# A change to a kernel

A Trainium2 kernel in Tile. Each change is traced through the code before it is run; then its result is given, and at the end why.

## The inputs

From the reference program:

~~~python
D_MODEL = 1024
BATCH = 1
SEQ = 512
DEPTH = 1
CHUNK = 64
QBLK = 128
N_MIXERS = 4
N_MEM = 256
ATT_HEADS = 16
ATT_HD = D_MODEL // ATT_HEADS
ML_HEADS = 4
ML_DK = D_MODEL // 2 // ML_HEADS
ML_DV = D_MODEL // ML_HEADS
GLA_HEADS = 4
GLA_DK = D_MODEL // 2 // GLA_HEADS
GLA_DV = D_MODEL // GLA_HEADS
GLA_RANK = 16
GLA_TAU = 16.0
XA_HEADS = 4
XA_HD = D_MODEL // XA_HEADS
D_FF = 2816
CONV_W = 3
DN_ALPHA = (2.0 * DEPTH) ** 0.25
DN_BETA = (8.0 * DEPTH) ** -0.25
LN_EPS = 1e-5
RMS_EPS = 1e-6
FOX_F_BIAS = 2.0
ML_F_BIAS = 3.0
SB_IN = 3 * D_MODEL
FOX_IN = 3 * D_MODEL + ATT_HEADS
ML_WIDTHS = [ML_HEADS * ML_DK, ML_HEADS * ML_DK, ML_HEADS * ML_DV, ML_HEADS * ML_DV, ML_HEADS, ML_HEADS]
GLA_WIDTHS = [GLA_HEADS * GLA_DK, GLA_HEADS * GLA_DK, GLA_HEADS * GLA_DV, GLA_HEADS * GLA_DV, GLA_RANK]
F32 = jnp.float32
HEAD_A = 64
N_HEADS_A = 8
C_A = N_HEADS_A * HEAD_A
R_DECAY = 64
R_ICLR = 64
R_VRES = 32
GN_EPS = HEAD_A * 1e-5
C_B = 512
C_C = 512
N_POOL_GROUPS = 4
def setup_inputs(seed=0):
    out = dict(first_inputs(seed))
    for name, value in second_inputs(seed + 1).items():
        if name != "x":
            out[name + "_2"] = value
    return out
def setup_inputs(seed=0):
    import zlib
    import numpy as np
    out = dict(_drawn_inputs(seed))
    spreads = {}
    factors = {'ffn_conv_b': 4.148,
     'rwkv_w_up_2': 28.766,
     'rwkv_a0_2': 4.333,
     'rwkv_k_k_2': 13.595,
     'rwkv_gn_b_2': 7.606,
     'rwkv_k_a_2': 2.693}
    for name, (base, spread) in spreads.items():
        noise = np.random.default_rng([zlib.crc32(name.encode()), seed]).standard_normal(out[name].shape)
        drawn = base * np.exp(spread * noise) if base else spread * noise
        out[name] = __import__('jax').numpy.asarray(drawn.astype(out[name].dtype))
    for name, factor in factors.items():
        out[name] = (out[name] * factor).astype(out[name].dtype)
    return out
~~~

## The kernel

This version passes the check below. Parts that the changes do not touch are left out, as marked.

~~~python
import math
from contextlib import ExitStack
import concourse.bass as bass
import concourse.tile as tile
from concourse import mybir
from concourse._compat import with_exitstack
from concourse.masks import make_identity
F32 = mybir.dt.float32
F32R = mybir.dt.float32r
I32 = mybir.dt.int32
AF = mybir.ActivationFunctionType
ALU = mybir.AluOpType
PSUM = bass.MemoryType.PSUM
P = 128
S = 512
D = 1024
KC = D // P
NT = S // P
M = 256
HD = 64
NPAIR = 8
FF = 2816
NF = FF // P
ALPHA = 2.0 ** 0.25
LN_EPS = 1e-5
RMS_EPS = 1e-6
MAGIC = 0x5F3759DF
COLS = {}
_at = 0
for _n, _w in (("ffw0", 2 * NF), ("ffw1", 2 * NF), ("ffw2", 2 * NF), ("ffb", 2 * NF), ("mu", 17), ("w0", 4), ("a0", 4),
               ("k_k", 4), ("k_a", 4), ("r_k", 4), ("gn_w", 4), ("gn_b", 4), ("cw0", 4), ("cw1", 4), ("cw2", 4),
# ... lines 32 to 34 left out
C0 = float(math.exp(-0.5))
GN_EPS = 64e-5
def f32(ap):
    return ap.bitcast(F32)
class Split:
    def __init__(self, hi, lo):
        self.hi, self.lo = hi, lo
@with_exitstack
def model_kernel(ctx: ExitStack, tc: tile.TileContext, a: dict, out: bass.AP, dbg: dict):
    nc = tc.nc
    stop = dbg.get("stop")
    V, G, A, T = nc.vector, nc.gpsimd, nc.scalar, nc.tensor
    ctx.enter_context(tc.manual_schedule())
    const = ctx.enter_context(tc.tile_pool(name="const", bufs=1))
    wp = ctx.enter_context(tc.tile_pool(name="wp", bufs=1))
    big = ctx.enter_context(tc.tile_pool(name="big", bufs=1))
    sm = ctx.enter_context(tc.tile_pool(name="sm", bufs=1))
    psp = ctx.enter_context(tc.tile_pool(name="psp", bufs=1, space=PSUM))
    ALLS = slice(None)
    tok = lambda t: slice(t * P, (t + 1) * P)
    rows = lambda c: slice(32 * c, 32 * c + 32)
    hrow = lambda e: slice(HD * e, HD * e + HD)
    c3 = lambda x: x.rearrange("p (c t) -> p c t", t=32)
    def bank(tag, name, shape=None):
        return psp.tile(shape or [P, S], F32, tag=tag, bufs={"g": 3, "a": 2, "b": 2, "c": 1}[tag], name=name)
    def bigt(name, shape, dt=F32R):
        return big.tile(shape, dt, tag="B", bufs=5, name=name)
    def big_split(name, shape):
        return Split(bigt(name + "h", shape), bigt(name + "l", shape))
# ... lines 64 to 72 stand in the diff
            return False
        raws[i] = wp.tile([P, 1024], F32, tag="wr", bufs=RAW, name="wr")
        nc.sync.dma_start(raws[i], units[i])
        loaded[0] += 1
# ... lines 77 to 89 stand in the diff
    def w_take():
        i = taken[0]
        taken[0] += 1
        while i not in ready:
            w_load()
            if not w_conv():
                assert i in ready, "no room for the weights"
        return ready.pop(i)
    def w_done(n=1):
# ... lines 99 to 105 stand in the diff
        return Split(w.hi.rearrange("p (k n) -> p k n", k=k, n=n), w.lo.rearrange("p (k n) -> p k n", k=k, n=n))
    back = []
    clock = [0]
    QUANT = dbg.get("quant", 1700)
    def tick():
        pump()
        for b in list(back):
            if b[1] > 0:
                b[1] -= 1
                continue
            try:
                b[1] = (next(b[0]) or 1) - 1
            except StopIteration:
# ... lines 119 to 124 stand in the diff
    def mm(ps, l, r, start, stop):
        T.matmul(ps, l, r, start=start, stop=stop)
        clock[0] += max(r.shape[-1], 256) / 2.4
        if clock[0] >= QUANT:
            clock[0] = 0
            return True
        return False
    def mm3(ps, pairs, start=True, stop=True, ticks=True):
        n = len(pairs)
        for z in range(3):
            for j, (l, r) in enumerate(pairs):
                due = mm(ps, (l.hi, l.hi, l.lo)[z], (r.hi, r.lo, r.hi)[z], start=start and z == 0 and j == 0,
                         stop=stop and z == 2 and j == n - 1)
                if due and ticks:
                    tick()
    def split_from(ps, hi, lo):
        A.copy(hi, ps)
        V.tensor_tensor(lo, ps, f32(hi), ALU.subtract)
    def split_to(x, hi, lo):
        A.copy(hi, x)
        G.tensor_tensor(lo, x, f32(hi), ALU.subtract)
        return Split(hi, lo)
    def gemm_T(ps, w, x, t0=0, t1=S):
        wv = view(w, KC, P)
        mm3(ps, [(sub(wv, ALLS, k), sub(x, ALLS, k, slice(t0, t1))) for k in range(KC)])
    def chunk(x, n=S, tag="g"):
        ps = bank(tag, "ps_chunk")
        gemm_T(ps[:, 0:n], w_take(), x, 0, n)
        w_done()
        return ps
    def chunks_by_halves(tags, x, between):
        pss = [bank(t, "ps_lead") for t in tags]
        ws = [w_take() for _ in tags]
        for h in range(2):
            for c, (ps, w) in enumerate(zip(pss, ws)):
                gemm_T(ps[:, h * 256:(h + 1) * 256], w, x, h * 256, (h + 1) * 256)
                if h == 0:
                    between(c)
                else:
                    w_done()
# ... lines 165 to 183 stand in the diff
        return colp[:, o:o + n]
    def row_param(make, src, name):
        t = make(name, [P, D])
# ... lines 187 to 204 stand in the diff
    merge_units = lambda n: [u for d in range(0, 8, 2)
                             for u in (a["w_in"][41 + 8 * n + d], a["w_br"][n, d // 2], a["w_in"][42 + 8 * n + d])]
    units += merge_units(1)
    units += [a["w_in"][4 * n + p] for p in (2, 3) for n in range(3)]
    units += [a["w_in"][c + i] for i in range(4) for c in (33, 37)]
# ... lines 210 to 216 stand in the diff
    at_ctx = ExitStack()
    at = at_ctx.enter_context(tc.tile_pool(name="at", bufs=1))
    def att(tag, bufs, name, shape=None, dt=F32):
        return at.tile(shape or [P, S], dt, tag=tag, bufs=bufs, name=name)
    def load_x(k):
        x_raw[k] = att("w", 5, "xr")
        nc.scalar.dma_start(x_raw[k], a["xT"][k])
    def conv_x(k):
# ... lines 225 to 230 stand in the diff
    w_load()
    w_load()
    conv_x(0)
    w_conv()
    for k in range(1, KC):
        if k + 3 < KC:
            load_x(k + 3)
        conv_x(k)
        if k == 3:
            w_conv()
    colp = const.tile([P, a["cols"].shape[1]], F32, name="colp")
    nc.scalar.dma_start(colp, a["cols"])
    ident = const.tile([P, P], F32, name="ident")
    make_identity(nc, ident)
    masks = at.tile([P, 3, S], F32, name="masks")
    G.memset(masks, 0.0)
    for m, o in [(0, 0), (0, 384), (1, 384), (2, 128), (2, 384)]:
        G.affine_select(out=masks[:, m, o:o + P], in_=masks[:, m, o:o + P], pattern=[[-1, P]],
                        compare_op=ALU.is_gt, fill=1.0, base=0, channel_multiplier=1)
    def gemm_qk():
        ps = chunk(xT)
        r = Split(att("qk", 8, "qkh", dt=F32R), att("qk", 8, "qkl", dt=F32R))
        split_from(ps, r.hi, r.lo)
        return r
    vws = []
    def gemm_v(vs, t):
        if not vws:
            vws.extend(view(w_take(), 4, 256) for _ in range(2))
        ps = bank("g", "ps_v", [P, 2, 2, HD])
        mm3(ps.rearrange("p a b d -> p (a b d)"),
            [(sub(xT, ALLS, k, tok(t)), sub(vws[k // 4], ALLS, k % 4)) for k in range(KC)])
        if t == NT - 1:
            vws.clear()
            w_done(2)
        v = att("v", 8, "v", [P, 2, 4, HD], F32R)
        A.copy(v[:, :, 0::3, :], ps)
        V.tensor_tensor(v[:, :, 1:3, :], ps, f32(v[:, :, 0::3, :]), ALU.subtract)
        vs.append(v)
    def attention(hp, q, k, vs):
        w, wT = {}, {}
        def scores(ps, e, i, o):
            n = (i + 1) * P
            mm3(ps[:, o:o + n], [(sub(q, hrow(e), tok(i)), sub(k, hrow(e), slice(0, n)))], ticks=False)
        def weights_of(pss, m):
            keep = att("keep", 2, "keep")
            n = S // len(pss)
            for j, ps in enumerate(pss):
                A.activation(keep[:, j * n:(j + 1) * n], ps[:, 0:n], AF.Sigmoid, scale=-0.125)
# ... lines 279 to 281 left out
            G.tensor_tensor(t[:, 0:S - 1], r[:, 1:S], r[:, 0:S - 1], ALU.subtract)
            zero = {0: t[:, 127:512:384], 1: t[:, 511:512], 2: t[:, 255:512:256]}[m]
            G.memset(zero, 0.0)
            return t
        def group(parts):
            ps = bank("b", "ps_t", [P, 4, P])
            s = Split(att("wth", 5, "wth", dt=F32R), att("wtl", 5, "wtl", dt=F32R))
            for n, (e, i, j) in enumerate(parts):
                src, o = w[e, i]
                T.transpose(ps[:, n], src[:, o + j * P:o + (j + 1) * P], ident)
                wT.setdefault((e, j), (s, n))
            split_from(ps.rearrange("p a b -> p (a b)"), s.hi, s.lo)
        pss = [bank("a", "ps_s") for _ in range(2)]
        for e in range(2):
            scores(pss[e], e, 1, 0)
        t = weights_of(pss, 2)
        w[0, 1], w[1, 1] = (t, 0), (t, 256)
        yield
        for e in range(2):
            ps = bank("a", "ps_s")
# ... lines 302 to 305 left out
            yield
            ps = bank("a", "ps_s")
            scores(ps, e, 3, 0)
            w[e, 3] = (weights_of([ps], 1), 0)
            yield
        def values(e):
            ps = bank("c", "ps_o")
            for j in range(4):
                s, n = wT[e, j]
                wid = (4 - j) * P
                lhs = vs[j][:, hp % 2, 2 * e:2 * e + 2, :].rearrange("p a d -> p (a d)")
                for z, part in enumerate((s.hi, s.lo)):
                    T.matmul(ps[:, j * P:S], lhs, part[:, n * P:n * P + wid],
                             start=(j == 0 and z == 0), stop=(j == 3 and z == 1))
            own, oth = hrow(e), hrow(1 - e)
            A.copy(tmp[own], ps[oth])
            V.tensor_tensor(y[own], ps[own], tmp[own], ALU.add)
        group([(0, i, 0) for i in range(4)])
        group([(0, 1, 1), (0, 2, 1), (0, 3, 1), (0, 3, 3)])
        yield
        group([(0, 2, 2), (0, 3, 2), (1, 2, 2), (1, 3, 2)])
        yield
        group([(1, i, 0) for i in range(4)])
        group([(1, 1, 1), (1, 2, 1), (1, 3, 1), (1, 3, 3)])
        y, tmp = att("y", 1, "y"), att("yt", 1, "yt")
        yield
        values(0)
        yield
        values(1)
        split_to(y, yT.hi[:, hp], yT.lo[:, hp])
    vs = {0: [], 1: [], 2: [], 3: []}
    for hp in range(NPAIR):
        if hp and hp % 2 == 0:
            for t in (2, 3):
                gemm_v(vs[hp // 2], t)
        q = gemm_qk()
        k = gemm_qk()
        if hp == 0:
            for t in range(NT):
                gemm_v(vs[0], t)
        elif hp % 2 and hp < 7:
            for t in (0, 1):
# ... lines 348 to 353 stand in the diff
        nc.scalar.dma_start(m_raw[i], a["memT"][2 * i:2 * i + 2].rearrange("k p m -> p k m"))
    memT = bigt("memT", [P, 2, KC, M])
    memT = Split(memT[:, 0], memT[:, 1])
    for i in range(4):
        A.copy(memT.hi[:, 2 * i:2 * i + 2], m_raw[i])
        V.tensor_tensor(memT.lo[:, 2 * i:2 * i + 2], m_raw[i], f32(memT.hi[:, 2 * i:2 * i + 2]), ALU.subtract)
    kT = bigt("kT", [P, 2, KC, M])
    kT = Split(kT[:, 0], kT[:, 1])
    for c in range(KC):
        ps = chunk(memT, M)
        split_from(ps[:, 0:M], kT.hi[:, c], kT.lo[:, c])
    drain()
    def dump(tiles):
        for k, t in enumerate(tiles):
            nc.sync.dma_start(out[k], t)
    if stop == "y1":
        for k in range(NPAIR):
            t = att("keep", 2, "dbg")
            V.tensor_tensor(t, f32(yT.hi[:, k]), f32(yT.lo[:, k]), ALU.add)
# ... lines 373 to 376 left out
    hres = bigt("hres", [P, NT, D], F32)
    for t in range(NT):
        nc.scalar.dma_start(hres[:, t], a["x"][t])
    stats = {}
    def half(t, n):
        return hres[:, t, n * 512:(n + 1) * 512]
    def row_stats(t, n):
        if n == 0:
            stats[t] = sm.tile([P, 2, 6], F32, tag="bn", bufs=4, name="bn")
        V.bn_stats(stats[t][:, n], half(t, n))
    def add_residual(ps, t, n, scale=ALPHA):
        if scale is None:
            V.tensor_tensor(half(t, n), half(t, n), ps, ALU.add)
        else:
            V.scalar_tensor_tensor(half(t, n), half(t, n), scale, ps, ALU.mult, ALU.add)
    def moments(t):
        mv = sm.tile([P, 2], F32, tag="mv", bufs=4, name="mv")
        V.bn_aggr(mv, stats[t])
        return mv
    def layer_norm(pool, t, g, b):
        mv = moments(t)
        rs = rsqrt(mv[:, 1:2], LN_EPS)
# ... lines 399 to 454 stand in the diff
        pss = [bank("g", "ps_v2") for _ in range(2)]
        for k in range(KC):
            for m in range(2):
# ... lines 458 to 465 stand in the diff
    if stop == "h1":
        dump([hres[:, t] for t in range(NT)])
        xa_ctx.close()
        return
    qT = big_split("qT", [P, KC, S])
    oT = {}
    def memory_head(h):
        pT = Split(four("pTh", [P, 2, S], F32R), four("pTl", [P, 2, S], F32R))
        prs = []
        for t0 in (0, 2):
            ps = bank("a", "ps_z", [P, 2, M])
            for u in range(2):
                mm3(ps[:, u], [(sub(qT, ALLS, 2 * h + c, tok(t0 + u)), sub(kT, ALLS, 2 * h + c)) for c in range(2)],
                    ticks=False)
            mx, nm, sums, ri = (sm.tile([P, 2], F32, tag=n, bufs=4, name=n) for n in ("mx", "nm", "sums", "ri"))
            V.reduce_max(mx, ps, mybir.AxisListType.X)
            V.tensor_scalar(nm, mx, -1.0 / 16, None, ALU.mult)
            e = xa.tile([P, 2, M], F32, tag="e", bufs=2, name="e")
            for u in range(2):
                A.activation(e[:, u], ps[:, u], AF.Exp, scale=1.0 / 16, bias=nm[:, u:u + 1], accum_out=sums[:, u:u + 1])
            V.reciprocal(ri, sums)
            for u in range(2):
                G.tensor_scalar(e[:, u], e[:, u], ri[:, u:u + 1], None, ALU.mult)
            prs.append(e)
            yield
        for t0, pr in zip((0, 2), prs):
            ps = bank("b", "ps_pT", [P, 2, 2, P])
            for u in range(2):
                for m in range(2):
                    T.transpose(ps[:, m, u], pr[:, u, m * P:(m + 1) * P], ident)
            d = (ALLS, ALLS, slice(t0 * P, (t0 + 2) * P))
            split_from(ps.rearrange("p m u t -> p m (u t)"), pT.hi[d], pT.lo[d])
            yield
        for c in range(2):
            ps = bank("c", "ps_o2")
            o = h * 256 + c * P
            mm3(ps, [(sub(vm, ALLS, m, slice(o, o + P)), sub(pT, ALLS, m)) for m in range(2)], ticks=False)
# ... lines 503 to 511 stand in the diff
        if c % 2:
# ... lines 513 to 530 stand in the diff
        return
# ... lines 532 to 538 stand in the diff
        cw = lambda r: col(f"ffw{r}", j)
        c = ff.tile([P, S], F32, tag="c", bufs=3, name="c")
        A.activation(c, ps, AF.Identity, scale=cw(2), bias=col("ffb", j))
        for r in (1, 0):
            V.scalar_tensor_tensor(c[:, 2 - r:S], ps[:, 0:S - 2 + r], cw(r), c[:, 2 - r:S], ALU.mult, ALU.add)
        return c
# ... lines 545 to 559 stand in the diff
            for isv in range(2):
                ps = lead.pop(0) if lead else chunk(hT)
                cs.append(conv(f + NF * isv, ps))
# ... lines 563 to 594 stand in the diff
                for f in range(f0, f1):
                    if (f - f0) % 2 == 0:
                        w = view(w_take(), 2, 512)
                    for t in range(NT):
                        mm3(pss[t], [(sub(gv[f], ALLS, tok(t)), sub(w, ALLS, (f - f0) % 2))], start=f == f0, stop=f == f1 - 1)
                    if (f - f0) % 2:
                        w_done()
                for t in range(NT):
                    finish_down(t, n, pss[t])
    if stop == "x2":
# ... lines 605 to 613 stand in the diff
    def temp(name, shape=None, dt=F32):
# ... lines 615 to 657 stand in the diff
        ps = proj_in()
        s = make(name)
        A.activation(s, ps, AF.Identity, scale=om[:, j:j + 1])
        V.scalar_tensor_tensor(s[:, 1:S], ps[:, 0:S - 1], col("mu", j), s[:, 1:S], ALU.mult, ALU.add)
        return s
    def silu(x, name, ps=False):
        sg = temp(name + "_s")
        A.activation(sg, x, AF.Sigmoid)
        (V if ps else G).tensor_tensor(sg, x, sg, ALU.mult)
        return sg
    NB2 = 2
    misc = bigt("misc", [P, 16, 2, P], F32)
    ar = misc[:, 0:8].rearrange("p (q z h) e d -> p q z (h e d)", q=2, z=2)
    u = misc[:, 8:12]
    st = [misc[:, 12 + z] for z in range(2)]
    dk = misc[:, 14]
    wa = b2.tile([P, S], F32, name="wa")
    pc = b2.tile([P, NB2, 16, 1], F32, name="pc")
    rkv, bvs, keep = {}, {}, {}
    def rwkv_pair(p, ab):
        r, k, v = rkv.pop(p)
        q = p % NB2
        sg, ai = slot("sg"), slot("ai")
        for z, (o, b) in enumerate(((sg, "w0"), (ai, "a0"))):
            ps = bank("b", "ps_wa")
            T.matmul(ps, wup[hrow(z), tok(p)], wa[hrow(z)], start=True, stop=True)
            A.activation(o, ps, AF.Sigmoid, bias=col(b, p))
        sq = slot("sq")
        A.activation(sq, k, AF.Square, scale=col("k_k", p))
        cs = slot("cs")
        V.tensor_tensor_scan(cs, reset.rearrange("p c t -> p (c t)"), sg, 0.0, ALU.mult, ALU.add)
        yield 2
        ps = bank("b", "ps_ss")
        for t in range(NT):
            T.matmul(ps[:, 2 * t:2 * t + 2], sq[:, tok(t)], bd1[:, :, 0], start=True, stop=True)
        ss = sm.tile([P, 8], F32, tag="ss", bufs=2, name="ss")
        V.tensor_scalar(ss, ps[:, 0:8], 1e-24, None, ALU.max)
        ri = rsqrt(ss, 0.0)
        rb = slot("rb", [P, 8, HD])
        A.copy(rb, ri.unsqueeze(2).to_broadcast([P, 8, HD]))
        km = slot("km")
        A.activation(km, ai, AF.Identity, scale=col("k_a", p), bias=oka[:, p:p + 1])
        G.tensor_tensor(km, k, km, ALU.mult)
        dec = b2.tile([P, 16, 33], F32, tag="dec", bufs=1, name="dec")
        G.memset(dec[:, :, 0:1], 1.0)
        A.activation(dec[:, :, 1:33], c3(cs), AF.Exp, scale=-C0)
        inv = slot("inv")
        A.activation(inv, cs, AF.Exp, scale=C0)
        yield 2
        ps = bank("b", "ps_ri")
        for t in range(NT):
            T.transpose(ps[:, tok(t)], rb[:, 2 * t:2 * t + 2].rearrange("p a b -> p (a b)"), ident)
        kk = slot("kk")
        V.scalar_tensor_tensor(kk, k, col("k_k", p), ps, ALU.mult, ALU.mult)
        rk = slot("rk")
        V.scalar_tensor_tensor(rk, r, col("r_k", p), km, ALU.mult, ALU.mult)
        G.tensor_copy(pc[:, q], dec[:, :, 32:33])
        V.tensor_tensor(c3(ar[:, q, 0]), c3(kk), dec[:, :, 0:32], ALU.mult)
        G.tensor_tensor(c3(ar[:, q, 1]), c3(r), dec[:, :, 1:33], ALU.mult)
        yield 2
        ps = bank("b", "ps_rk")
        T.matmul(ps, bd1.rearrange("p a b -> p (a b)"), rk, start=True, stop=True)
# ... lines 720 to 725 left out
        G.tensor_tensor(kt, km, inv, ALU.mult)
        last = pc[:, q].to_broadcast([P, 16, 32])
# ... lines 728 to 762 left out
    def rwkv_steps(b):
# ... lines 764 to 796 left out
        def chunk_solve(p, n):
            src = keep[p][0][0] if n == 0 else avs.pop(p)
# ... lines 799 to 839 left out
        for g in range(16):
# ... lines 841 to 868 left out
            mv = sm.tile([P, 4, 2], F32, tag="gmv", bufs=2, name="gmv")
# ... lines 870 to 899 left out
        ps = proj_in()
        cu = temp("cu")
        A.copy(cu, ps)
        ps = proj_in()
        V.tensor_tensor(cu, ps, cu, ALU.mult)
        y = temp("cy")
        A.activation(y, cu, AF.Identity, scale=col("cw2", i))
        for r in (1, 0):
            V.scalar_tensor_tensor(y[:, 2 - r:S], cu[:, 0:S - 2 + r], col(f"cw{r}", i), y[:, 2 - r:S], ALU.mult, ALU.add)
        ps = proj_in()
# ... lines 910 to 915 left out
        ps = proj_in()
# ... lines 917 to 930 left out
        ps = bank("g", "ps_mix")
# ... lines 932 to 934 left out
    def merge(n):
# ... lines 936 to 939 left out
        for d in range(KC):
# ... lines 941 to 947 left out
            mm3(ps, [(sub(wv, ALLS, d % 2, k), y[k]) for k in range(4)])
            if d % 2:
                w_done()
            if n == 1:
                V.tensor_tensor(merged[:, d], ps, g, ALU.mult)
            else:
                V.tensor_tensor(g, ps, g, ALU.mult)
                G.tensor_tensor(merged[:, d], merged[:, d], g, ALU.add)
# ... lines 956 to 959 left out
    ps = proj_in()
    A.activation(wa, ps, AF.Identity, scale=om[:, 16:17])
    V.scalar_tensor_tensor(wa[:, 1:S], ps[:, 0:S - 1], col("mu", 16), wa[:, 1:S], ALU.mult, ALU.add)
    A.activation(wa[0:64], wa[0:64], AF.Tanh)
    def rwkv_in(b):
        drain()
        beside(rwkv_steps(b))
# ... lines 967 to 976 left out
    pw = quad("pw", [P, 2, 4, P], F32R)
# ... lines 978 to 982 left out
    drain()
    for p in range(4):
        rwkv_out(p)
    if stop == "ya":
        for p in range(4):
            t = slot("dbg")
            V.tensor_tensor(t, f32(ya[p].hi), f32(ya[p].lo), ALU.add)
            nc.sync.dma_start(out[p], t)
        return
    mg = {}
    def fin(d):
        if not mg:
            mg["s"] = big_split("mg", [P, KC, S])
        A.copy(mg["s"].hi[:, d], mT["t"][:, d])
        G.tensor_tensor(mg["s"].lo[:, d], mT["t"][:, d], f32(mg["s"].hi[:, d]), ALU.subtract)
    post = quad("post", [P, D])
    nc.scalar.dma_start(post, a["post_w"][0].partition_broadcast(P))
    merge(0)
    xr = bigt("xr", [P, NT, D], F32)
    for t in range(NT):
        nc.scalar.dma_start(xr[:, t], x2[t])
    oh = [slot(f"oh{t}") for t in range(NT)]
    def finish_out(t, n, ps):
        if n == 0:
            stats[t] = sm.tile([P, 2, 6], F32, tag="bn", bufs=4, name="bn")
            A.copy(oh[t], ps)
        V.bn_stats(stats[t][:, n], ps)
        if n == 0:
            return
        mv = moments(t)
        ms = sm.tile([P, 1], F32, tag="ms", bufs=4, name="ms")
        V.scalar_tensor_tensor(ms, mv[:, 0:1], mv[:, 0:1], mv[:, 1:2], ALU.mult, ALU.add)
        rs = rsqrt(ms, RMS_EPS)
        for z, src in ((0, oh[t]), (1, ps)):
            cs = slice(512 * z, 512 * z + 512)
            f = temp("fin")
# ... lines 1019 to 1025 stand in the diff
    r = {}
    def cols(w):
        k, n = w.shape
        return w.reshape(k // P, P, n // P, P).transpose(2, 1, 0, 3).reshape(n // P, P, k)
    def rows(w, n, kc):
        k, m = w.shape
        return w.reshape(k // (P * kc), kc, P, m // n, n).transpose(3, 0, 2, 1, 4).reshape(m // n, k // (P * kc), P, kc * n)
    def tok(x):
        return x.T.reshape(x.shape[1] // P, P, x.shape[0])
    x, mem = i["x"][0], i["mem"][0]
    r["xT"] = tok(x)
    r["x"] = x.reshape(NT, P, D)
    r["memT"] = tok(mem)
    sb = i["sb_win"][0]
    r["w_qk"] = cols(sb[:, :2 * D])
    r["w_v"] = rows(sb[:, 2 * D:], 256, 4)
    r["w_o"] = rows(i["mix_wo"][0], 512, 2)
    r["w_xk"] = cols(i["xa_wkv"][0][:, :D])
    r["w_xv"] = rows(i["xa_wkv"][0][:, D:], 512, 2)
    r["w_xq"] = cols(i["xa_wq"][0])
    r["w_xo"] = rows(i["xa_wo"][0], 512, 2)
    r["w_up"] = cols(i["ffn_up"][0])
    r["w_dn"] = rows(i["ffn_down"][0], 512, 2)
# ... lines 1049 to 1054 left out
    r["cols"] = np.concatenate([v.reshape(-1, P).T for v in vecs] + [inv], axis=1)
# ... lines 1056 to 1058 left out
    r["w_out"] = rows(s("w_out"), 512, 2)
    r["w_up"], r["w_ff"] = s("rwkv_w_up"), r["w_up"]
    r["a_up"] = s("rwkv_a_up")
    r["pool_w"] = s("pool_w")
    r["pre_w"], r["post_w"] = i["pre_norm_w_2"], i["post_norm_w_2"]
    r["ln_g"] = i["ln_g"][0]
    r["ln_b"] = i["ln_b"][0]
    return {k: np.ascontiguousarray(v) for k, v in r.items()}
def build(nc, arrays, out_shape, dbg):
    args = {n: nc.dram_tensor(f"in_{n}_dram", v.shape, mybir.dt.from_np(v.dtype), kind="ExternalInput").ap()
# ... lines 1069 to 1072 left out
def kernel(**inputs):
    import concourse.bacc as _bacc
    from concourse.bass_utils import run_bass_kernel_spmd as _run
    nc = _bacc.Bacc("TRN2", target_bir_lowering=False, num_devices=1)
    arrays = pack(inputs)
    build(nc, arrays, (1, S, D), {})
    r = _run(nc, [{f"in_{n}_dram": v for n, v in arrays.items()}], core_ids=[0])
    return r.results[0]["out_0_dram"]
~~~

## The check

Each version is built for the chip and then run in the instruction-level simulator with its race detector on. The run must end, and the outputs must be finite and agree with the reference within bounds. A version can fail by a data race, a semaphore race, a deadlock, NaN or inf, wrong values, a read of memory that it has not written, or a refusal by the build. The simulator fills memory that was never written with NaN and refuses most reads of bytes that still belong to an earlier tile. Tile gives a tile its slot at its first write; tiles of one tag take their slots in the order in which the code first writes them, while other ready work may be reordered; a deadlock over slots is found when the kernel is built.

## Change 1, to the kernel above

~~~diff
--- before.py
+++ after.py
@@ -64,9 +64,11 @@
     def sub(s, *idx):
         return Split(s.hi[idx], s.lo[idx])
     units = []
-    loaded, conved, taken, freed = [0], [0], [0], [0]
-    raws, ready = {}, {}
+    spare_units = set()
+    loaded, conved, taken, ringed, freed = [0], [0], [0], [0], [0]
+    raws, ready, spare = {}, {}, []
     RAW, CONV = 2, 4
+    ahead, lo_of = [2], [V]
     def w_load():
         i = loaded[0]
         if i >= len(units) or i >= conved[0] + RAW:
@@ -77,13 +79,21 @@
         return True
     def w_conv():
         i = conved[0]
-        if i >= loaded[0] or i >= freed[0] + CONV:
+        if i >= loaded[0]:
             return False
+        if i in spare_units:
+            if not spare:
+                return False
+            w = spare.pop(0)
+        elif ringed[0] >= freed[0] + CONV:
+            return False
+        else:
+            w = Split(wp.tile([P, 1024], F32R, tag="wh", bufs=CONV, name="wh"),
+                      wp.tile([P, 1024], F32R, tag="wl", bufs=CONV, name="wl"))
+            ringed[0] += 1
         raw = raws.pop(i)
-        w = Split(wp.tile([P, 1024], F32R, tag="wh", bufs=CONV, name="wh"),
-                  wp.tile([P, 1024], F32R, tag="wl", bufs=CONV, name="wl"))
         A.copy(w.hi, raw)
-        V.tensor_tensor(w.lo, raw, f32(w.hi), ALU.subtract)
+        lo_of[0].tensor_tensor(w.lo, raw, f32(w.hi), ALU.subtract)
         ready[i] = w
         conved[0] += 1
         return True
@@ -99,7 +109,7 @@
         freed[0] += n
     def pump():
         w_load()
-        if conved[0] < taken[0] + 2:
+        if conved[0] < taken[0] + ahead[0]:
             w_conv()
         w_load()
     def view(w, k, n):
@@ -119,6 +129,9 @@
                 back.remove(b)
     def drain():
         while back:
+            tick()
+    def until(done):
+        while not done():
             tick()
     def beside(gen, wait=0):
         back.append([gen, wait])
@@ -165,19 +178,18 @@
         return pss
     def rsqrt(v, eps):
         n = v.shape[1]
-        new = lambda name, dt=F32: sm.tile([P, n], dt, tag=f"rs{n}", bufs=8, name=name)
-        ve, yi, y, t = new("rs_v"), new("rs_i", I32), new("rs_y"), new("rs_t")
+        new = lambda name: sm.tile([P, n], F32, tag=f"rs{n}", bufs=12, name=name)
+        ve, nv, y, t = new("rs_v"), new("rs_n"), new("rs_y"), new("rs_t")
         V.tensor_scalar(ve, v, eps, None, ALU.add)
-        V.tensor_scalar(yi, ve.bitcast(I32), 1, None, ALU.logical_shift_right)
-        V.tensor_scalar(y.bitcast(I32), yi, -1, MAGIC, ALU.mult, ALU.add)
+        V.tensor_scalar(nv, v, eps, -0.5, ALU.add, ALU.mult)
+        V.tensor_scalar(y.bitcast(I32), ve.bitcast(I32), -0.5, float(MAGIC), ALU.mult, ALU.add)
         for _ in range(3):
             if n == 1:
-                V.scalar_tensor_tensor(t, y, ve, y, ALU.mult, ALU.mult)
+                V.scalar_tensor_tensor(t, y, nv, y, ALU.mult, ALU.mult)
             else:
                 V.tensor_tensor(t, y, y, ALU.mult)
-                V.tensor_tensor(t, t, ve, ALU.mult)
-            V.tensor_scalar(t, t, -0.5, 1.5, ALU.mult, ALU.add)
-            V.tensor_tensor(y, y, t, ALU.mult)
+                V.tensor_tensor(t, t, nv, ALU.mult)
+            V.scalar_tensor_tensor(y, t, 1.5, y, ALU.add, ALU.mult)
         return y
     def col(name, j=0, n=1):
         o = COLS[name] + j
@@ -187,18 +199,27 @@
         nc.scalar.dma_start(t, src.partition_broadcast(P))
         return t
     parts = [(0, 14), (14, 22)]
+    def rows_units(name, cs):
+        for n in range(2):
+            for c in cs:
+                if n:
+                    spare_units.add(len(units))
+                units.append(a[name][n, c])
     for hp in range(NPAIR):
         qk = [a["w_qk"][hp], a["w_qk"][NPAIR + hp]]
         v = lambda g: [a["w_v"][g, 0], a["w_v"][g, 1]]
         units += qk + v(0) if hp == 0 else qk + v((hp + 1) // 2) if hp % 2 and hp < 7 else qk
     units += [a["w_xk"][c] for c in range(8)]
-    units += [a["w_o"][n, c] for n in range(2) for c in range(4)]
+    rows_units("w_o", range(4))
     units += [a["w_xv"][n, c] for n in range(2) for c in range(4)]
     units += [a["w_xq"][c] for c in range(8)]
-    units += [a["w_xo"][n, c] for n in range(2) for c in range(4)]
+    rows_units("w_xo", range(4))
     for f0, f1 in parts:
         units += [a["w_ff"][j] for c in range(f0, f1) for j in (c, NF + c)]
-        units += [a["w_dn"][n, c] for n in range(2) for c in range(f0 // 2, f1 // 2)]
+        if f1 == NF:
+            rows_units("w_dn", range(f0 // 2, f1 // 2))
+        else:
+            units += [a["w_dn"][n, c] for n in range(2) for c in range(f0 // 2, f1 // 2)]
     units += [a["w_in"][16]]
     units += [a["w_in"][4 * n + p] for p in (0, 1) for n in range(3)]
     units += [a["w_in"][c + i] for i in range(4) for c in (21, 25, 17, 29)]
@@ -210,7 +231,7 @@
     units += merge_units(2)
     units += [a["w_in"][12 + p] for p in range(4)]
     units += merge_units(0)
-    units += [a["w_out"][n, c] for n in range(2) for c in range(4)]
+    rows_units("w_out", range(4))
     xT = big_split("xT", [P, KC, S])
     yT = big_split("yT", [P, NPAIR, S])
     x_raw = {}
@@ -225,6 +246,25 @@
         xr = x_raw.pop(k)
         A.copy(xT.hi[:, k], xr)
         V.tensor_tensor(xT.lo[:, k], xr, f32(xT.hi[:, k]), ALU.subtract)
+    om = const.tile([P, 17], F32, name="om")
+    oka = const.tile([P, 4], F32, name="oka")
+    bd1 = const.tile([P, 2, HD], F32, name="bd1")
+    tri = const.tile([P, 2, 32], F32, name="tri")
+    wup = const.tile([P, 512], F32, name="wup")
+    def small_constants():
+        V.tensor_scalar(om, col("mu", 0, 17), -1.0, 1.0, ALU.mult, ALU.add)
+        V.tensor_scalar(oka, col("k_a", 0, 4), -1.0, 1.0, ALU.mult, ALU.add)
+        nc.scalar.dma_start(wup[0:64], a["w_up"])
+        nc.scalar.dma_start(wup[64:128], a["a_up"])
+        G.memset(bd1, 0.0)
+        for e in range(2):
+            G.memset(bd1[hrow(e), e], 1.0)
+        G.memset(tri, 1.0)
+        for c in range(4):
+            for z in range(2):
+                v = tri[rows(c), z]
+                G.affine_select(out=v, in_=v, pattern=[[1, 32]], compare_op=ALU.is_gt if z == 0 else ALU.is_ge,
+                                fill=0.0, base=0, channel_multiplier=-1)
     w_load()
     for k in range(4):
         load_x(k)
@@ -348,6 +388,7 @@
                 gemm_v(vs[(hp + 1) // 2], t)
         drain()
         beside(attention(hp, q, k, vs[hp // 2]))
+    small_constants()
     m_raw = []
     for i in range(4):
         m_raw.append(att("qk", 8, "mr", [P, 2, M]))
@@ -399,56 +440,70 @@
         tmp = pool.tile([P, D], F32, tag="lnt", bufs=1, name="lnt")
         V.scalar_tensor_tensor(tmp, hres[:, t], mv[:, 0:1], g, ALU.subtract, ALU.mult)
         V.scalar_tensor_tensor(hres[:, t], tmp, rs, b, ALU.mult, ALU.add)
-    def to_T(src, hT, t):
+    def to_T(src, hT, t, c, diag=None):
+        ps = bank("b", "ps_hT", [P, 4, P])
+        for k in range(4):
+            s = src[:, (4 * c + k) * P:(4 * c + k + 1) * P]
+            if diag is None:
+                T.transpose(ps[:, k], s, ident)
+            else:
+                T.matmul(ps[:, k], s, diag, start=True, stop=True)
+        d = (ALLS, slice(4 * c, 4 * c + 4), tok(t))
+        split_from(ps, hT.hi[d], hT.lo[d])
+    PLAN = [((0, 1), 0, 0, 8), ((0,), 1, 0, 8), ((1,), 1, 0, 8)] + [((t,), n, 0, 8) for t in (2, 3) for n in range(2)]
+    def gemm_rows(x, finish, room, plan=PLAN):
+        spare.extend(room)
+        ahead[0], lo_of[0] = 4, G
+        ws = {}
+        pss = {}
+        for step in plan:
+            if callable(step):
+                step()
+                continue
+            ts, n, k0, k1 = step
+            for k in range(k0, k1):
+                if (n, k // 2) not in ws:
+                    ws[n, k // 2] = view(w_take(), 2, 512)
+                for t in ts:
+                    if k == 0:
+                        pss[t, n] = bank("g", "ps_rows")
+                    mm3(pss[t, n], [(sub(x(k), ALLS, tok(t)), sub(ws[n, k // 2], ALLS, k % 2))], start=k == 0, stop=k == 7)
+                if k % 2 and n == 0 and ts[-1] == 3:
+                    w_done()
+            if k1 == 8:
+                for t in ts:
+                    finish(t, n, pss.pop((t, n)))
+        ahead[0], lo_of[0] = 2, V
+    def spare_in(h, l):
+        h, l = (x.rearrange("p a b -> p (a b)").rearrange("p (u n) -> p u n", n=1024) for x in (h, l))
+        return [Split(h[:, i], l[:, i]) for i in range(4)]
+    turned = set()
+    def turn(src, hT, t, diag=None):
         for c in range(2):
-            ps = bank("b", "ps_hT", [P, 4, P])
-            for k in range(4):
-                T.transpose(ps[:, k], src[:, (4 * c + k) * P:(4 * c + k + 1) * P], ident)
-            d = (ALLS, slice(4 * c, 4 * c + 4), tok(t))
-            split_from(ps, hT.hi[d], hT.lo[d])
-    def gemm_rows(x, finish, early=None, late=None, tags0="ggaa", n_units=4, k0=0, acc=False):
-        nk = 2 * n_units
-        lhs = lambda k, t: sub(x(k), ALLS, tok(t))
-        ws = [view(w_take(), 2, 512) for _ in range(n_units)]
-        pss = {}
-        order = [(t0, k) for t0 in (0, 2) for k in range(nk)]
-        if early is not None:
-            order = [(t0, k) for t0 in (0, 2) for k in range(early)] + [(t0, k) for t0 in (0, 2) for k in range(early, nk)]
-        for t0, k in order:
-            for t in (t0, t0 + 1):
-                if k == 0:
-                    pss[t] = bank(tags0[t], "ps_rows")
-                mm3(pss[t], [(lhs(k, t), sub(ws[k // 2], ALLS, k % 2))], start=k == 0, stop=k == nk - 1)
-            if t0 == 2 and k % 2:
-                w_done()
-            if k == nk - 1:
-                for t in (t0, t0 + 1):
-                    finish(t, 0, pss[t])
-        ws = [view(w_take(), 2, 512) for _ in range(n_units)]
-        for t in range(NT):
-            ps = bank("g", "ps_rows")
-            for k in range(nk):
-                mm3(ps, [(lhs(k, t), sub(ws[k // 2], ALLS, k % 2))], start=k == 0, stop=k == nk - 1)
-                if t == NT - 1 and k % 2:
-                    w_done()
-            finish(t, 1, ps)
-            if late is not None and t:
-                late(t - 1)
+            to_T(src, hT(), t, c, diag)
+            if c == 0:
+                yield
+        turned.add(t)
     xa_ctx = ExitStack()
     xa = xa_ctx.enter_context(tc.tile_pool(name="xa", bufs=1))
     def four(name, shape, dt=F32):
         return xa.tile(shape, dt, tag="four", bufs=2, name=name)
     ln_g, ln_b = row_param(four, a["ln_g"][0], "ln_g"), row_param(four, a["ln_b"][0], "ln_b")
-    hT = Split(*[xa.tile([P, KC, S], F32R, tag="hT", bufs=2, name=f"h1T{z}") for z in range(2)])
-    def finish_norm(pool, ln_g, ln_b):
+    xa_big = lambda name: xa.tile([P, KC, S], F32R, tag="hT", bufs=2, name=name)
+    hT = Split(xa_big("h1Th"), xa_big("h1Tl"))
+    def finish_norm(pool, ln_g, ln_b, hT):
         def finish(t, n, ps):
             add_residual(ps, t, n)
             row_stats(t, n)
             if n == 1:
                 layer_norm(pool, t, ln_g, ln_b)
+                beside(turn(hres[:, t], hT, t), 4)
         return finish
-    gemm_rows(lambda k: sub(yT, ALLS, k), finish_norm(xa, ln_g, ln_b), late=lambda t: to_T(hres[:, t], hT, t))
-    vm = xa.tile([P, 2, 2, D], F32R, name="vm")
+    def eight(name, shape):
+        return xa.tile(shape, F32R, tag="eight", bufs=2, name=name)
+    gemm_rows(lambda k: sub(yT, ALLS, k), finish_norm(xa, ln_g, ln_b, lambda: hT),
+              spare_in(eight("wxh", [P, 8, 512]), eight("wxl", [P, 8, 512])))
+    vm = eight("vm", [P, 2, 2, D])
     vm = Split(vm[:, 0], vm[:, 1])
     for n in range(2):
         ws = [view(w_take(), 2, 512) for _ in range(4)]
@@ -458,8 +513,6 @@
                 mm3(pss[m], [(sub(memT, ALLS, k, tok(m)), sub(ws[k // 2], ALLS, k % 2))], start=k == 0, stop=k == KC - 1)
             if k % 2:
                 w_done()
-            if n == 0 and k == 5:
-                to_T(hres[:, 3], hT, 3)
         for m in range(2):
             d = (ALLS, m, slice(n * 512, (n + 1) * 512))
             split_from(pss[m], vm.hi[d], vm.lo[d])
@@ -503,9 +556,11 @@
             split_from(ps, oT[2 * h + c].hi, oT[2 * h + c].lo)
             if c == 0:
                 yield
-    for i, t in enumerate((bigt("oT0", [P, 4, 2, S]), xa.tile([P, 4, 2, S], F32R, name="oT1"))):
+    for i, t in enumerate((bigt("oT0", [P, 4, 2, S]), eight("oT1", [P, 4, 2, S]))):
         for c in range(4):
             oT[4 * i + c] = Split(t[:, c, 0], t[:, c, 1])
+    until(lambda: len(turned) == NT)
+    turned.clear()
     for c in range(KC):
         ps = chunk(hT)
         split_from(ps, qT.hi[:, c], qT.lo[:, c])
@@ -513,18 +568,16 @@
             if c > 1:
                 drain()
             beside(memory_head(c // 2))
+    ln_g, ln_b = row_param(four, a["ln_g"][1], "ln_g"), row_param(four, a["ln_b"][1], "ln_b")
+    room = spare_in(xa_big("wxh"), xa_big("wxl"))
     h2 = {}
-    def late2(t):
-        if "s" not in h2:
-            h2["s"] = big_split("h2T", [P, KC, S])
-        to_T(hres[:, t], h2["s"], t)
-    ln = {}
-    def finish2(t, n, ps):
-        if not ln:
-            ln["gb"] = row_param(four, a["ln_g"][1], "ln_g"), row_param(four, a["ln_b"][1], "ln_b")
-        finish_norm(xa, *ln["gb"])(t, n, ps)
-    gemm_rows(lambda k: oT[k], finish2, early=6, late=late2)
-    hT = h2["s"]
+    def h2T():
+        if not h2:
+            h2["t"] = big_split("h2T", [P, KC, S])
+        return h2["t"]
+    gemm_rows(lambda k: oT[k], finish_norm(xa, ln_g, ln_b, h2T), room,
+              [((0, 1), 0, 0, 6), ((0,), 1, 0, 6), drain, ((0, 1), 0, 6, 8), ((0,), 1, 6, 8)] + PLAN[2:])
+    hT = h2T()
     if stop == "h2":
         dump([hres[:, t] for t in range(NT)])
         xa_ctx.close()
@@ -532,7 +585,16 @@
     xa_ctx.close()
     ff_ctx = ExitStack()
     ff = ff_ctx.enter_context(tc.tile_pool(name="ff", bufs=1))
-    ln_g, ln_b = (row_param(lambda n, s: ff.tile(s, F32, name=n), a[n][2], n) for n in ("ln_g", "ln_b"))
+    ff_row = lambda n, s: ff.tile(s, F32, name=n)
+    ln_g, ln_b = (row_param(ff_row, a[n][2], n) for n in ("ln_g", "ln_b"))
+    pre = row_param(ff_row, a["pre_w"][0], "pre")
+    dram = ctx.enter_context(tc.tile_pool(name="dram", bufs=1, space=bass.MemoryType.DRAM))
+    x2 = dram.tile([NT, P, D], F32, name="x2")
+    h3 = {}
+    def h3T():
+        if not h3:
+            h3["t"] = big_split("h3T", [P, KC, S])
+        return h3["t"]
     gv = {}
     gv_big = {}
     def conv(j, ps):
@@ -545,15 +607,19 @@
     def gated(f, cg, cv):
         A.activation(cg, cg, AF.Gelu_apprx_tanh)
         G.tensor_tensor(cv, cg, cv, ALU.mult)
-        i = f - (0 if f < 14 else 14)
-        if i < 8:
-            if i % 4 == 0:
-                gv_big[i // 4] = bigt("gvb", [P, 4, 2, S])
-            g = gv_big[i // 4][:, i % 4]
+        if f < 8:
+            if f % 4 == 0:
+                gv_big[f // 4] = bigt("gvb", [P, 4, 2, S])
+            g = gv_big[f // 4][:, f % 4]
         else:
-            g = ff.tile([P, 2, S], F32R, tag="gv", bufs=6, name="gv")
+            g = ff.tile([P, 2, S], F32R, tag="gv", bufs=8, name="gv")
         gv[f] = split_to(cv, g[:, 0], g[:, 1])
-    lead = chunks_by_halves("ggga", hT, lambda c: late2(3) if c == 1 else None)
+    def halves_ready(c):
+        if c == 3:
+            until(lambda: len(turned) == NT)
+    until(lambda: {0, 1} <= turned)
+    lead = chunks_by_halves("ggga", hT, halves_ready)
+    turned.clear()
     for pi, (f0, f1) in enumerate(parts):
         for f in range(f0, f1):
             cs = []
@@ -563,32 +629,31 @@
             gated(f, *cs)
         last = pi == 1
         def finish_down(t, n, ps):
-            if n == 1 and last:
-                add_residual(ps, t, n, None)
-                row_stats(t, 1)
-                finish_block(t)
-            else:
-                add_residual(ps, t, n, None if last else ALPHA)
-                if last:
-                    row_stats(t, 0)
+            add_residual(ps, t, n, None if last else ALPHA)
+            if last:
+                row_stats(t, n)
+                if n == 1:
+                    layer_norm(ff, t, ln_g, ln_b)
+                    if stop != "x2":
+                        beside(second_in(t, *second_norm(t)), 4)
+        def second_norm(t):
+            nc.scalar.dma_start(x2[t], hres[:, t])
+            sq = ff.tile([P, D], F32, tag="sq", bufs=1, name="sq")
+            ms = sm.tile([P, 1], F32, tag="ms", bufs=4, name="ms")
+            A.activation(sq, hres[:, t], AF.Square, accum_out=ms)
+            hp = ff.tile([P, D], F32, tag="hp", bufs=2, name="hp")
+            G.tensor_tensor(hp, hres[:, t], pre, ALU.mult)
+            return ms, hp
+        def second_in(t, ms, hp):
+            ms2 = sm.tile([P, 1], F32, tag="ms2", bufs=4, name="ms2")
+            V.tensor_scalar(ms2, ms, 1.0 / D, None, ALU.mult)
+            nx = rsqrt(ms2, RMS_EPS)
+            diag = ff.tile([P, P], F32, tag="diag", bufs=2, name="diag")
+            V.tensor_scalar(diag, ident, nx, None, ALU.mult)
+            yield 2
+            yield from turn(hp, h3T, t, diag)
         if last:
-            nx = {}
-            def finish_block(t):
-                mv = moments(t)
-                rs = rsqrt(mv[:, 1:2], LN_EPS)
-                nb = sm.tile([P, 1], F32, tag="nb", bufs=4, name="nb")
-                V.scalar_tensor_tensor(nb, mv[:, 0:1], -1.0, rs, ALU.mult, ALU.mult)
-                h = hres[:, t]
-                A.activation(h, h, AF.Identity, scale=rs, bias=nb)
-                V.tensor_tensor(h, h, ln_g, ALU.mult)
-                G.tensor_tensor(h, h, ln_b, ALU.add)
-                sq = ff.tile([P, D], F32, tag="lnt", bufs=1, name="sq")
-                ms = sm.tile([P, 1], F32, tag="ms", bufs=4, name="ms")
-                A.activation(sq, h, AF.Square, accum_out=ms)
-                ms2 = sm.tile([P, 1], F32, tag="ms2", bufs=4, name="ms2")
-                V.tensor_scalar(ms2, ms, 1.0 / D, None, ALU.mult)
-                nx[t] = rsqrt(ms2, RMS_EPS)
-            gemm_rows(lambda k: gv[f0 + k], finish_down, n_units=4)
+            gemm_rows(lambda k: gv[f0 + k], finish_down, spare_in(bigt("wxh", [P, 8, 512]), bigt("wxl", [P, 8, 512])))
         else:
             for n in range(2):
                 pss = [bank(t, "ps_d") for t in ("aabb" if n == 0 else "gggc")]
@@ -605,9 +670,11 @@
         dump([hres[:, t] for t in range(NT)])
         ff_ctx.close()
         return
+    until(lambda: {0, 1} <= turned)
+    hT = h3T()
+    lead = chunks_by_halves("ggga", hT, halves_ready)
+    drain()
     ff_ctx.close()
-    dram = ctx.enter_context(tc.tile_pool(name="dram", bufs=1, space=bass.MemoryType.DRAM))
-    x2 = dram.tile([NT, P, D], F32, name="x2")
     b2 = ctx.enter_context(tc.tile_pool(name="b2", bufs=1))
     def slot(name, shape=None, dt=F32):
         return b2.tile(shape or [P, S], dt, tag="p", bufs=26, name=name)
@@ -615,43 +682,9 @@
         return b2.tile(shape or [P, S], dt, tag="e", bufs=4, name=name)
     def quad(name, shape, dt=F32):
         return b2.tile(shape, dt, tag="q4", bufs=3, name=name)
-    om = const.tile([P, 17], F32, name="om")
-    V.tensor_scalar(om, col("mu", 0, 17), -1.0, 1.0, ALU.mult, ALU.add)
-    oka = const.tile([P, 4], F32, name="oka")
-    V.tensor_scalar(oka, col("k_a", 0, 4), -1.0, 1.0, ALU.mult, ALU.add)
-    bd1 = const.tile([P, 2, HD], F32, name="bd1")
     reset = b2.tile([P, 16, 32], F32, name="reset")
-    tri = const.tile([P, 2, 32], F32, name="tri")
-    wup = b2.tile([P, 512], F32, name="wup")
-    nc.scalar.dma_start(wup[0:64], a["w_up"])
-    nc.scalar.dma_start(wup[64:128], a["a_up"])
-    pre = quad("pre", [P, D])
-    nc.scalar.dma_start(pre, a["pre_w"][0].partition_broadcast(P))
-    hT = big_split("h3T", [P, KC, S])
-    def second_in(t):
-        nc.scalar.dma_start(x2[t], hres[:, t])
-        tmp = quad("rmt", [P, D])
-        V.scalar_tensor_tensor(tmp, hres[:, t], nx[t], pre, ALU.mult, ALU.mult)
-        to_T(tmp, hT, t)
-    second_in(0)
-    second_in(1)
-    def small_constants():
-        G.memset(bd1, 0.0)
-        for e in range(2):
-            G.memset(bd1[hrow(e), e], 1.0)
-        G.memset(reset, 1.0)
-        G.memset(reset[:, :, 0:1], 0.0)
-        G.memset(tri, 1.0)
-        for c in range(4):
-            for z in range(2):
-                v = tri[rows(c), z]
-                G.affine_select(out=v, in_=v, pattern=[[1, 32]], compare_op=ALU.is_gt if z == 0 else ALU.is_ge,
-                                fill=0.0, base=0, channel_multiplier=-1)
-    def between4(c):
-        if c in (1, 2):
-            second_in(c + 1)
-    lead = chunks_by_halves("ggga", hT, between4)
-    small_constants()
+    G.memset(reset, 1.0)
+    G.memset(reset[:, :, 0:1], 0.0)
     def proj_in():
         return lead.pop(0) if lead else chunk(hT)
     def shifted(j, name, make):
@@ -1019,7 +1052,7 @@
             V.scalar_tensor_tensor(f, src, rs, post[:, cs], ALU.mult, ALU.mult)
             (V if z else G).tensor_tensor(f, f, xr[:, t, cs], ALU.add)
             nc.sync.dma_start(out[0, tok(t), cs], f)
-    gemm_rows(lambda k: sub(mg["s"], ALLS, k), finish_out)
+    gemm_rows(lambda k: sub(mg["s"], ALLS, k), finish_out, spare_in(bigt("wxh", [P, 8, 512]), bigt("wxl", [P, 8, 512])))
 def pack(inputs):
     import numpy as np
     i = {k: np.asarray(v) for k, v in inputs.items()}
~~~

### Trace

1. The diff, hunk by hunk.
- Weight stream: new `spare_units`, `spare`, `ringed`, `ahead`, `lo_of`. `w_conv` writes either a ring pair (`wh`/`wl`, 4 each) or a spare pair. The engine for lo is switchable.
- `until`: runs `tick` until a predicate holds.
- `rsqrt`: new seed and Newton form, tag `rs{n}` with 12 buffers.
- `rows_units`: lists units n-major and marks n=1 as spare for `w_o`, `w_xo`, the second part of `w_dn`, and `w_out`.
- `small_constants` moves earlier; `om`, `oka`, `bd1`, `tri`, `wup` go to `const`.
- `to_T` does one half per call, optionally by a diagonal matmul. `gemm_rows` follows a plan. `turn` is a background generator.
- xa phase: tags `hT` (2), `eight` (2), `four` (2); `ln_g`/`ln_b` of the second norm are now made before `gemm_rows`; its plan contains `drain`.
- ff phase: `gv` 8 buffers, `sq`, `hp`, `diag`, `pre`, spare pair in tag B, `second_norm`/`second_in`.
- b2: leading chunks move before `ff_ctx.close()`; final `gemm_rows` gets a B spare pair.

2. `w_conv`: does the count of spares agree with the units? Each `rows_units` call marks 4 units (for `w_dn`, `range(7, 11)` is 4), and `spare_in` returns 4 pairs. `if not spare: return False` holds conversion until `gemm_rows` extends the list. Ring units are counted by `ringed`, and `if k % 2 and n == 0 and ts[-1] == 3: w_done()` gives 4 frees for 4 ring units in `PLAN`. The counts balance. `G.tensor_tensor(w.lo, raw, f32(w.hi))` has only SBUF operands, so GpSimd's lack of a PSUM port does not matter.

3. `rsqrt`: is the new form right? The bits of `ve` are read as an int and converted to fp32, multiplied by -0.5, added to `float(MAGIC)`, and written as int32. The Trainium skill says the Vector engine computes in fp32 and converts integers, exact only below 2^24; here the rounding touches only low bits of a seed. Then t = -0.5·v·y² and `(t + 1.5) * y` is the Newton step, three times. The scalar `nv` is [P,1] when n is 1. Each call makes four tiles, and 12 buffers hold three calls. No fault arises.

4. `small_constants` at its new place: `colp` is loaded before, `bd1`, `tri`, `om`, `oka`, `wup` are defined before the call, and their readers come later. It closes.

5. First `gemm_rows`, for `w_o`, with `PLAN`. Takes: step ((0, 1), 0) takes (0,0) to (0,3); step ((0,), 1) takes (1,0) to (1,3). Units are listed in the same order by `for n in range(2): for c in cs`. Banks `g`: tiles 0 and 1 of n=0, then one at a time, within 3. `turn` runs behind with `lambda: hT`; the name still means h1T until `until(lambda: len(turned) == NT)` ends. That closes.

6. Second `gemm_rows`, for `w_xo`, plan `[((0, 1), 0, 0, 6), ((0,), 1, 0, 6), drain, ((0, 1), 0, 6, 8), ((0,), 1, 6, 8)] + PLAN[2:]`. In which order are the weights taken?
- Step 1, k 0..5: (0,0), (0,1), (0,2) receive units (0,0), (0,1), (0,2).
- Step 2, k 0..5: keys (1,0), (1,1), (1,2) are absent, so `ws[n, k // 2] = view(w_take(), 2, 512)` runs three times. `w_take` is strictly sequential (`i = taken[0]`), so they receive units (0,3), (1,0), (1,1).
- After `drain`: (0,3) receives unit (1,2), and (1,3) receives (1,3).
`rows_units("w_xo", range(4))` lists (0,3) before (1,0), and nothing reorders it. Four of eight weight blocks are therefore multiplied with the wrong K slices or columns. That would give finite wrong values, if the program runs.

7. The `four` tag at the same place: who holds its two slots? `xa.tile(shape, dt, tag="four", bufs=2, name=name)` serves `ln_g`, `ln_b` and, in every head, `pT = Split(four("pTh", ...), four("pTl", ...))`.
In the qT loop, c=1 queues head 0; c=3 drains and queues head 1; c=5 drains and queues head 2; c=7 drains and queues `memory_head(3)`. `beside` only does `back.append([gen, wait])`, so the body of head 3 has not begun when the loop ends.
The next line is `ln_g, ln_b = row_param(four, a["ln_g"][1], "ln_g"), row_param(four, a["ln_b"][1], "ln_b")`. `row_param` issues its DMA at once, so both tiles are first written here. Head 2's pair is fully read after the c=7 drain, so these two DMAs take both slots.

8. Following on: head 3 starts on ticks inside `gemm_rows`. Its `pTh` and `pTl` are the next tiles of `four`, first written by `split_from(..., pT.hi[d], pT.lo[d])`. Both slots belong to `ln_g` and `ln_b`, whose last readers are `layer_norm(pool, t, ln_g, ln_b)` for t = 3, at the end of the plan.
Even the first norm, t = 0, needs k = 6 and 7: `x(6)` and `x(7)` are `oT[6]` and `oT[7]`, that is `oT[2 * h + c]` for h = 3. Those come from a matmul over `pT` of head 3.
So pT(3) waits for the release of `ln_g`, which waits for the norm of t = 3, which waits for oT[6..7], which wait for pT(3). Could the order be relaxed? Tiles of one tag are first written in code order, and the norm depends on head 3's data in any schedule. The cycle stands. The replaced code made the rows lazily, in `finish2`, whose first call came after k = 7.

9. Could the lookup in step 6 stop the trace earlier? Unit 4 is spare and `spare` holds 4 pairs from `xa_big`, whose slots free after the qT chunks read h1T. `assert i in ready` therefore does not fire. Emission goes on, and `drain` empties `back`.

10. Tag B afterwards, briefly. Before h2T: kT, hres, qTh, qTl, oT0 are live (5). h2T is first written after the `drain`, when kT and qT are dead. Then gvb0 and gvb1 fit beside hres and h2T. The wxh/wxl pair follows gvb, and h3T follows h2T. The `gv` tag needs 6 tiles, then 8, with part 0 read out before. No cycle appears there.

11. `until` loops: `turned.add(t)` sits at the end of every `turn`, each generator is in `back` when waited for, and clears come after the waits. The diagonal path multiplies `hp` transposed by `diag` in fp32, which scales each token column by `nx`; that agrees with the removed `nx[t]` scaling.

12. Weighing. Two faults are found. The slot cycle on `four` is certain on every schedule and is met while the kernel is built, before any value exists. The misordered `w_xo` units would give wrong values, but only in a run that the cycle prevents. The forecast is a deadlock over the two `four` slots, between the second norm's rows and head 3's `pT`.

Verdict before the run: it deadlocks (chance of passing: 2 in 100).

### Result

The version deadlocked.

~~~text
DeadlockException: Deadlock detected!
Tile pTh_3706 (needed by I-3777, InstTensorCopy from kernel.py::154) is waiting for a slot of tag 'four' of pool 'xa' (bufs=2); all of that tag's slots are held by ln_b_3690, ln_g_3688.
Tile wr_3789 (needed by I-3790, InstDMACopy from kernel.py::77) is waiting for a slot of tag 'wr' (without tag= or offset=, a tile's tag is its name) of pool 'wp' (bufs=2); all of that tag's slots are held by wr_3739, wr_3770.
If the tiles on a line above must be live at the same time, raise bufs= for their tag or give some of them another tag.
  line 1111, in kernel: build(nc, arrays, (1, S, D), {})
  line 1104, in build: with tile.TileContext(nc) as tc:
~~~

## Trying a fix

Steps 7 and 8 found it: `ln_g_3688` and `ln_b_3690` hold both `four` slots that `pTh_3706` needs for I-3777. The rows must follow head 3's `drain`. Step 6's `w_xo` misorder is a second fault; units must be listed in the plan's take order.

~~~diff
--- before.py
+++ after.py
@@ -214,5 +214,6 @@
     units += [a["w_xv"][n, c] for n in range(2) for c in range(4)]
     units += [a["w_xq"][c] for c in range(8)]
-    rows_units("w_xo", range(4))
+    for cs in (range(3), (3,)):
+        rows_units("w_xo", cs)
     for f0, f1 in parts:
         units += [a["w_ff"][j] for c in range(f0, f1) for j in (c, NF + c)]
@@ -569,5 +570,8 @@
                 drain()
             beside(memory_head(c // 2))
-    ln_g, ln_b = row_param(four, a["ln_g"][1], "ln_g"), row_param(four, a["ln_b"][1], "ln_b")
+    ln = {}
+    def norm_rows():
+        drain()
+        ln["gb"] = row_param(four, a["ln_g"][1], "ln_g"), row_param(four, a["ln_b"][1], "ln_b")
     room = spare_in(xa_big("wxh"), xa_big("wxl"))
     h2 = {}
@@ -576,6 +580,6 @@
             h2["t"] = big_split("h2T", [P, KC, S])
         return h2["t"]
-    gemm_rows(lambda k: oT[k], finish_norm(xa, ln_g, ln_b, h2T), room,
-              [((0, 1), 0, 0, 6), ((0,), 1, 0, 6), drain, ((0, 1), 0, 6, 8), ((0,), 1, 6, 8)] + PLAN[2:])
+    gemm_rows(lambda k: oT[k], lambda t, n, ps: finish_norm(xa, *ln["gb"], h2T)(t, n, ps), room,
+              [((0, 1), 0, 0, 6), ((0,), 1, 0, 6), norm_rows, ((0, 1), 0, 6, 8), ((0,), 1, 6, 8)] + PLAN[2:])
     hT = h2T()
     if stop == "h2":
~~~

Head 3 now writes and reads its `pT` pair before the rows claim `four`, and no `finish` runs before `norm_rows`. Two `rows_units` calls list (0,0..2), (1,0..2), (0,3), (1,3), as taken, with four ring and four spare units still. No buffer is added. The remaining risk is a later fault in the ff or b2 phase, or in left-out lines, that this deadlock hid; the recounted slots of tag B suggest none. Chance of passing: 80 in 100.

The patched version passed the check.

The passing run confirms that the two edits together suffice; no run tested the `w_xo` listing alone, and the patched version was not run on a chip. The patch cures both faults, and no further `drain` is added. It gives up the early load of the second norm's rows. Two uses of "must" are too strong: a tag of their own, if space allows, would also serve the rows, and taking the units in n-major order inside `gemm_rows` would also mend the weights.

## Why change 1 failed

A tile keeps its slot until its last use, read or write, and tiles of one tag are first written in code order. A tile whose last reader depends on queued work must therefore not take a slot that this work needs. Before the change, `if not ln:` in `finish2` kept the rows back until a norm's first product was complete.

The second fault has its own rule: `w_take` hands out units by position and knows no key, so where each block is taken at its first use, the list has to follow the plan's order of first use. Before the change, each column half took its four blocks at once, so `early=6` could split the K range without changing the order of the takes.

On a chip. The build stops while the instructions are being ordered, so no program exists and nothing reaches a chip.

The trace in hindsight. The forecast was right. Steps 7 and 8 decided it.

Step 1 is false in "`om`, `oka`, `bd1`, `tri`, `wup` go to `const`": the removed lines already allot the first four in `const`; only `wup` moves, from `b2`.

Step 6's second fault rests on the printed code, not on a run, since the deadlock stopped the build and the patched version mends both faults.

The patched version leaves the changes of steps 3, 10 and 11 alone, and it passed.

To carry over. When an allocation with an immediate first write is moved ahead of generator work that is still queued, check whether that work needs slots of the same tag, and whether the moved tile's last reader depends on it. When a consumption plan is reordered, check the sequential unit list against it.
